# A change to a kernel

A Trainium2 kernel in raw Bass. Each change is traced through the code before it is run; then its result is given, and at the end why.

## The inputs

From the reference program:

~~~python
D_MODEL = 1024
BATCH = 1
SEQ = 256
DEPTH = 1
RET_HEADS = 8
RET_HEAD_DIM = 64
RET_WIDTH = RET_HEADS * RET_HEAD_DIM
RET_CHUNK = 128
MLA_HEADS = 8
MLA_NOPE_DIM = 64
MLA_ROPE_DIM = 32
MLA_V_DIM = 64
MLA_Q_RANK = 256
MLA_KV_RANK = 128
MLA_WIDTH = MLA_HEADS * MLA_V_DIM
MIX_WIDTH = RET_WIDTH + MLA_WIDTH
IN_WIDTH = 4 * RET_WIDTH + MLA_Q_RANK + MLA_KV_RANK + MLA_ROPE_DIM
D_FF = 2816
CONV_WIDTH = 3
Q_BLOCK = 128
ROPE_BASE = 10000.0
EPS = 1e-6
ATTN_GROUPS = ((128, 1), (512, 4), (2048, 16))
ATTN_HEADS_PER_GROUP = 8
ATTN_HEAD_DIM = 64
ATTN_BLOCK = 128
N_ATTN_HEADS = len(ATTN_GROUPS) * ATTN_HEADS_PER_GROUP
ATTN_QKV_WIDTH = 3 * N_ATTN_HEADS * ATTN_HEAD_DIM
ATTN_OUT = ATTN_HEADS_PER_GROUP * ATTN_HEAD_DIM
GLA_HEADS = 4
GLA_DK = D_MODEL // 2
GLA_DV = D_MODEL
GLA_HK = GLA_DK // GLA_HEADS
GLA_HV = GLA_DV // GLA_HEADS
GLA_GATE_RANK = 16
GLA_TAU = 16.0
GLA_CHUNK = 64
D_FF_2 = 4 * D_MODEL
N_BRANCHES = 2
D_IN = sum(_IN_SIZES)
def setup_inputs(seed=0):
    out = dict(first_inputs(seed))
    for name, value in second_inputs(seed + 1).items():
        if name != "x":
            out[name + "_2"] = value
    return out
def setup_inputs(seed=0):
    import zlib
    import numpy as np
    out = dict(_drawn_inputs(seed))
    spreads = {}
    factors = {'ret_gn_w': 5.306,
     'mla_q_norm_w': 8.0,
     'mla_kv_norm_w': 8.0,
     'ffn_norm_w': 3.346,
     'conv_b': 6.606,
     'norm1_g_2': 3.893,
     'attn_q_norm_g_2': 8.0,
     'attn_k_norm_g_2': 8.0,
     'gla_gate_bias_2': 4.11,
     'gla_out_norm_g_2': 8.0,
     'branch_gate_bias_2': 4.026,
     'norm2_g_2': 3.252}
    for name, (base, spread) in spreads.items():
        noise = np.random.default_rng([zlib.crc32(name.encode()), seed]).standard_normal(out[name].shape)
        drawn = base * np.exp(spread * noise) if base else spread * noise
        out[name] = __import__('jax').numpy.asarray(drawn.astype(out[name].dtype))
    for name, factor in factors.items():
        out[name] = (out[name] * factor).astype(out[name].dtype)
    return out
~~~

## The kernel

This version passes the check below. Parts that the changes do not touch are left out, as marked.

~~~python
from collections import namedtuple
from contextlib import ExitStack
import numpy as np
import concourse.bass as bass
from concourse import mybir
P = 128
F32 = mybir.dt.float32
F32R = mybir.dt.float32r
I32 = mybir.dt.int32
ALU = mybir.AluOpType
ACT = mybir.ActivationFunctionType
AX = mybir.AxisListType
TOKENS, D = 256, 1024
TT = TOKENS // P
KT = D // P
EPS = 1e-6
RAW, RING = 3, 4
HALF = 1024
# ... lines 19 to 22 left out
QR, KVR = 256, 128
FF1 = 2816
CH1 = FF1 // 256
AH, AG, AD = 8, 3, 64
DIL = (1, 4, 16)
GH, GK, GV = 4, 128, 256
# ... lines 29 to 31 left out
AW = AG * AH * AD
# ... lines 33 to 39 left out
VEC = {}
# ... lines 41 to 88 left out
M_R = M_ATT + 6 * AG
# ... lines 90 to 95 left out
C_OUT, C_GLA, C_ATT, C_R = 9, 11, 16, 25
# ... lines 97 to 103 left out
def slab_table(w):
    def rows(x, k0, k1, c0, c1):
        return x[k0 * P:k1 * P, c0:c1].rearrange("(k p) c -> p k c", p=P)
    def chunk(x, c0, c1):
        return [(rows(x, k, k + 4, c0, c1), 2 * (c1 - c0), 0) for k in (0, 4)]
# ... lines 109 to 111 left out
    one += [(rows(w.w_uq[0], 0, 2, 0, 768), 768, 0), (rows(w.w_ukv[0], 0, 1, 0, 1024), 512, 0)]
# ... lines 113 to 117 left out
    two += [(rows(w_in_2, 0, KT, GA0, GA0 + 16), 64, 0)]
    two += chunk(w_in_2, GV0, GV0 + 512) + chunk(w_in_2, GV0 + 512, GV0 + 1024)
    for g in range(AG):
# ... lines 121 to 124 left out
    for c in range(GG0, GG0 + 2048, 256):
        two += [(rows(w_in_2, 0, KT, c, c + 256), HALF, 256)]
    attn = [(rows(w.w_attn_branch_2[0], 0, 4, c, c + 512), HALF, 512) for c in (0, 512)]
    gla = [(rows(w.w_gla_branch_2[0], 0, KT, c, c + 256), HALF, 256) for c in (0, 256, 512, 768)]
# ... lines 129 to 138 left out
    return 0 if m == M_END - 1 or (m > M_FF2 and (m - M_FF2) % 2 == 0) else 256
SEMAPHORES = (
    "x_in first_x0 first_x1 first_x2 first_x3 first_w0 first_w1 first_w2 act_warm pe_warm ident_in pos_in consts_in vecs_in fw_in gate_up_in levels_in dil_in out_stored "
    "hi_done lo_done mm_done acc_free0 acc_free1 "
    "act_chain dve_chain pool_chain "
    "ssq inverse_rms gain_in ffn_rms ffn_row ffn_row_in ffn_scaled ffn_hi_done ffn_lo_done x_scaled x_turned h_hi_done h_lo_done x_added x_tiles tile_done "
    "trig_arg trig latent_scaled latents_turned latents_hi latents_lo "
    "uq_pe_done mla_q_ready mla_pe_turned mla_peT mla_scores mla_masked mla_exp "
    "mla_turned mla_pt mla_inverse mla_pv mla_rows mla_o mla_hi mla_lo "
    "ret_roped ret_q_turned ret_k_turned ret_qT ret_kT ret_scores ret_masked ret_o_head "
    "ret_centred ret_sq ret_y mixed_turned mixed_hi mixed_lo "
    "ffn_low ffn_summed taps tap1 gate_conv val_conv gate_silu act_ready act_hi_done act_lo_done "
# ... lines 151 to 157 stand in the diff
).split()
Semaphores = namedtuple("Semaphores", SEMAPHORES)
def two_blocks_kernel(nc, w, consts, out):
    with ExitStack() as ctx:
        def sb(name, shape, dt=F32):
            return ctx.enter_context(nc.sbuf_tensor(name, shape, dt))
        bank = ctx.enter_context(nc.psum_tensor("bank", [P, 8, 512], F32))
        raw = sb("raw", [P, RAW, 2 * HALF])
        w_hi = sb("w_hi", [P, RING, HALF], F32R)
        w_lo = sb("w_lo", [P, RING, HALF], F32R)
        h_both = sb("h_both", [P, 2, KT, TOKENS], F32R)
        a_both = sb("a_both", [P, 2, 12, TOKENS], F32R)
# ... lines 170 to 174 left out
        st = sb("stats", [P, 96])
# ... lines 176 to 178 left out
        acc_free = (s.acc_free0, s.acc_free1)
# ... lines 180 to 184 left out
        h_hi, h_lo = h_both[:, 0], h_both[:, 1]
# ... lines 186 to 210 left out
        def pair(c, width=512):
            return bank[:, 2 * (c % 2):2 * (c % 2) + 2, 0:width]
# ... lines 213 to 232 left out
        gain0 = area(17600, KT)
        xT = area(17600 + KT, KT, TOKENS)
# ... lines 235 to 266 left out
        aqT = area(14624, 4 * AG, TOKENS)
        akT = area(17696, 4 * AG, TOKENS)
        av = area(20768, TT, AW)
        asq = area(23840, TT, 512)
        dil = area(24864, 9 * P)
        go = area(5120, TT, GH * GV)
        silu_r = area(0, TT, GH * GV)
        go_squares = area(23840, GH * GV)
        gates = (area(3072, KT, TOKENS), area(7168, KT, TOKENS))
# ... lines 276 to 284 left out
        def turn(dst, src, rows=P):
            return nc.tensor.transpose(dst, src, ident[0:rows, 0:rows])
        block = ctx.enter_context(nc.Block())
        @block.sync
        def _(sp):
            def load_slab(slot, m, dst, src):
                if not isinstance(m, int) or m >= RAW:
                    sp.wait_ge(s.lo_done, m * 2 - 2 * RAW + 2)
# ... lines 293 to 301 left out
            for q in range(4):
                at = 0 if q == 0 else KT + 2 * q * TOKENS
                end = KT + 2 * (q + 1) * TOKENS
# ... lines 305 to 338 left out
            sp.wait_ge(s.mm_done, 2 * M_FF1)
# ... lines 340 to 362 left out
        def _(gp):
# ... lines 364 to 369 left out
            for n in range(2 * AG + 1):
                v = st[:, 48:64] if n < 2 * AG else st[:, 16:24]
                y, t = [heads_newton[:, i, 0:v.shape[1]] for i in range(2)]
                gp.wait_ge(s.root_guessed, n + 1)
                for step in range(3):
                    link(nc.gpsimd.tensor_tensor(t, y, y, ALU.mult))
                    link(nc.gpsimd.tensor_tensor(t, t, v, ALU.mult))
                    link(nc.gpsimd.tensor_scalar(t, t, -0.5, 1.5, ALU.mult, ALU.add))
                    if step < 2:
                        link(nc.gpsimd.tensor_tensor(y, y, t, ALU.mult))
                nc.gpsimd.tensor_tensor(v, y, t, ALU.mult).then_inc(s.root_found, 1)
        @block.tensor
        def _(pe):
# ... lines 383 to 387 left out
            def half_rows(n, width, k0, kn, lhs, accs, first, last, ready=None, i=None):
                q = n % RING
                pe.wait_ge(s.lo_done, n + 1 if i is None else i * 12 + n + 1)
                for k in range(kn):
                    if ready:
                        ready(k0 + k)
                    for a in range(TT):
                        for acc, c0, c1 in accs[a]:
                            at = k * width
                            ins = passes(acc, lhs[0][:, k0 + k, a * P:(a + 1) * P], lhs[1][:, k0 + k, a * P:(a + 1) * P],
                                         w_hi[:, q, at + c0:at + c1], w_lo[:, q, at + c0:at + c1],
                                         first and k == 0, last and k == kn - 1)
                ins.then_inc(s.mm_done, 1)
            def last_halves(n, width, ks, kn, lhs, accs, ready=None):
                pe.wait_ge(s.lo_done, n + 2)
                for a in range(TT):
                    for e in range(2):
                        q = (n + e) % RING
                        for k in range(kn):
# ... lines 407 to 409 left out
                            for acc, c0, c1 in accs[a]:
                                at = k * width
                                ins = passes(acc, l_hi, l_lo, w_hi[:, q, at + c0:at + c1], w_lo[:, q, at + c0:at + c1],
                                             False, e == 1 and k == kn - 1)
                    ins.then_inc((s.tile_done, s.mm_done)[a], a + 1)
            def chunk_rows(n, c, width, lhs, ready=None, halves=(0, 1, 2, 3), kn=2, free=None):
                if halves == LAST:
                    last_halves(n + 2, width, (4, 6), kn, lhs, [[(pair(c, width)[:, a], 0, width)] for a in range(TT)],
                                ready)
                    return
                for e in halves:
                    if e == 0:
                        pe.wait_ge(acc_free[c % 2], c // 2 if free is None else free)
                    half_rows(n + e, width, kn * e, kn, lhs, [[(pair(c, width)[:, a], 0, width)] for a in range(TT)],
                              e == 0, e == KT // kn - 1, ready)
            def half_columns(n, kn, c, dst, lhs, i=None, ready=None):
                q = n % RING
                pe.wait_ge(s.lo_done, n + 1 if i is None else i * 12 + n + 1)
                for t in range(c):
                    for k in range(kn):
# ... lines 430 to 432 left out
                        wh, wl = w_hi[:, q, at:at + P], w_lo[:, q, at:at + P]
                        ins = passes(dst[:, t * TOKENS:(t + 1) * TOKENS], wh, wl, lhs[0][:, k, :], lhs[1][:, k, :],
                                     k == 0, k == kn - 1)
                ins.then_inc(s.mm_done, 1)
            def wide_columns(n, acc, i=None, ready=None, src=h_both, ks=range(KT)):
                q = n % RING
                pe.wait_ge(s.lo_done, n + 1 if i is None else i * 12 + n + 1)
                for k in ks:
                    if ready:
                        ready(k)
                    nc.tensor.matmul(acc.rearrange("p (o t) -> p o t", o=2), w_hi[:, q, k * P:(k + 1) * P], src[:, :, k, :],
                                     start=k == 0, stop=False)
                    ins = nc.tensor.matmul(acc[:, 0:TOKENS], w_lo[:, q, k * P:(k + 1) * P], src[:, 0, k, :],
                                           start=False, stop=k == KT - 1)
                if k == KT - 1:
                    ins.then_inc(s.mm_done, 1)
            def turn_x(src, added, banks=(4, 5, 6, 7)):
                for a in range(TT):
                    added(a)
                    for k in range(KT):
# ... lines 453 to 466 left out
            h, al = (h_hi, h_lo), (a_hi, a_lo)
# ... lines 468 to 481 left out
            pe.wait_ge(s.lo_done, 12)
            for a in range(TT):
                for k in range(2):
                    q = (10 + k) % RING
                    ins = passes(bank[:, 6, a * 256:(a + 1) * 256], a_hi[:, k, a * P:(a + 1) * P],
                                 a_lo[:, k, a * P:(a + 1) * P], w_hi[:, q, 512:768], w_lo[:, q, 512:768], k == 0, k == 1)
            ins.then_inc(s.uq_pe_done, 1)
            pe.wait_ge(s.acc_free1, 1)
            for j in range(MH // 2):
                for k in range(2):
                    q = (10 + k) % RING
                    ins = passes(bank[:, 2 + j // 2, j % 2 * TOKENS:(j % 2 + 1) * TOKENS], w_hi[:, q, j * P:(j + 1) * P],
                                 w_lo[:, q, j * P:(j + 1) * P], a_hi[:, k, :], a_lo[:, k, :], k == 0, k == 1)
            ins.then_inc(s.mm_done, 2)
            pe.wait_ge(s.lo_done, 13)
            for j in range(MH // 2):
                q = 12 % RING
                ins = passes(bank[:, 4 + j // 2, j % 2 * TOKENS:(j % 2 + 1) * TOKENS], w_hi[:, q, j * P:(j + 1) * P],
                             w_lo[:, q, j * P:(j + 1) * P], a_hi[:, 2, :], a_lo[:, 2, :], True, True)
            ins.then_inc(s.mm_done, 1)
# ... lines 502 to 513 left out
            def unit(n, u, k, c, lhs, first, last):
                q = n % RING
                if u == 0:
                    pe.wait_ge(s.lo_done, n + 1)
                for a in range(TT):
                    ins = passes(out_bank(c, a) if c >= C_OUT else pair(c)[:, a], lhs[0][:, k, a * P:(a + 1) * P], lhs[1][:, k, a * P:(a + 1) * P],
                                 w_hi[:, q, u * 512:u * 512 + 512], w_lo[:, q, u * 512:u * 512 + 512], first, last)
                if u == 1:
                    ins.then_inc(s.mm_done, 1)
# ... lines 523 to 651 left out
            pe.wait_ge(s.lo_done, 32)
            for a in range(TT):
                for k in range(4):
                    q, at = (30 + k // 2) % RING, k % 2 * 512
# ... lines 656 to 658 left out
                    ins = passes(out_bank(C_OUT + 1, a), a_hi[:, k, a * P:(a + 1) * P], a_lo[:, k, a * P:(a + 1) * P],
                                 w_hi[:, q, at:at + 512], w_lo[:, q, at:at + 512], False, k == 3)
                ins.then_inc((s.tile_done, s.mm_done)[a], a + 1)
            turn_half(0, 1)
            def up_part(n, acc, ks):
                q = n % RING
                pe.wait_ge(s.lo_done, n + 1)
                for k in ks:
                    ins = passes(acc[:, 0:TOKENS], w_hi[:, q, k * P:(k + 1) * P], w_lo[:, q, k * P:(k + 1) * P],
                                 h_hi[:, k, :], h_lo[:, k, :], k == 0, k == KT - 1)
                if k == KT - 1:
                    ins.then_inc(s.mm_done, 1)
# ... lines 671 to 682 left out
            low, high = range(4), range(4, KT)
# ... lines 684 to 700 left out
            up_part(n1 + 3, bank[:, 3, :], range(KT))
            for f in range(4):
                if f % 2 == 0:
                    pe.wait_ge(s.ffn_summed, f // 2 + 1)
                up_part(n1 + 4 + f, bank[:, f, :], range(KT))
# ... lines 706 to 718 left out
            def down_tile(a, n, at, final):
                for k in range(2):
                    q = (n + k) % RING
                    if a == 0:
                        pe.wait_ge(s.lo_done, n + k + 1)
                    for acc, c0, c1 in down_banks[a]:
                        ins = passes(acc, a_hi[:, at + k, a * P:(a + 1) * P], a_lo[:, at + k, a * P:(a + 1) * P],
                                     w_hi[:, q, c0:c1], w_lo[:, q, c0:c1], False, final and k == 1)
                    if a == 1:
                        ins.then_inc(s.mm_done, 1)
                    elif final and k == 1:
                        ins.then_inc(s.tile_done, 1)
            n2 = 2 * M_IN2
# ... lines 732 to 746 left out
            for a in range(TT):
                for e in range(4):
                    q = (n2 + e) % RING
                    if a == 0:
                        pe.wait_ge(s.lo_done, n2 + e + 1)
# ... lines 752 to 755 left out
                    for k in range(2):
                        t = 2 * e + k
                        ins = passes(pair(C_GLA)[:, a], h_hi[:, t, a * P:(a + 1) * P], h_lo[:, t, a * P:(a + 1) * P],
                                     w_hi[:, q, k * 512:(k + 1) * 512], w_lo[:, q, k * 512:(k + 1) * 512], t == 0, t == KT - 1)
                    if a == 1:
                        ins.then_inc(s.mm_done, 1)
            chunk_rows(n2 + 4, C_GLA + 1, 512, h)
            pe.wait_ge(s.acc_free1, 6)
            pe.wait_ge(s.inverse_rms, 2)
            for f in range(2):
                q = (n2 + 8 + f) % RING
                pe.wait_ge(s.lo_done, n2 + 9 + f)
                for k in range(4):
                    ins = passes(bank[0:16, 2, 0:TOKENS], w_hi[:, q, k * 16:(k + 1) * 16], w_lo[:, q, k * 16:(k + 1) * 16],
                                 h_hi[:, 4 * f + k, :], h_lo[:, 4 * f + k, :], f == k == 0, f == 1 and k == 3)
                ins.then_inc(s.mm_done, 1)
# ... lines 772 to 775 left out
            chunk_rows(n2 + 10, C_GLA + 3, 512, h, halves=(0, 1))
# ... lines 777 to 783 left out
            chunk_rows(n2 + 10, C_GLA + 3, 512, h, halves=(2, 3))
# ... lines 785 to 787 left out
            chunk_rows(n2 + 14, C_GLA + 4, 512, h)
# ... lines 789 to 793 left out
            def turn_heads(t):
                nth = t // 3 * 2 + t % 3
                pe.wait_ge(s.att_scaled, nth + 1)
                if nth == 0:
                    pe.wait_ge(s.gla_kT, 1)
                else:
                    pe.wait_ge(s.att_T, nth)
                turn_tiles(4, lambda a, k: a_tok[:, t % 3, a, k * P:(k + 1) * P], s.att_turned, (6, 7))
            def level(t):
# ... lines 803 to 808 left out
                for hd in range(GH):
# ... lines 810 to 812 left out
                    else:
                        for a in range(TT):
                            at, half = (hd % 2 * 2 + a) * P, P // 2
                            if t == 1:
                                ins = nc.tensor.matmul(bank[0:half, 4 + hd // 2, at + half:at + P],
                                                       k_[:, hd, a * P:a * P + half], q_[:, hd, a * P + half:(a + 1) * P],
                                                       start=True, stop=True)
                                continue
                            for e in range(2):
                                c = a * P + e * half
                                ins = nc.tensor.matmul(bank[e * half:(e + 1) * half, 4 + hd // 2,
                                                            at + e * half:at + (e + 1) * half],
# ... lines 825 to 831 stand in the diff
                chunk_rows(n2 + 18 + 4 * t, C_ATT + t, 512, h, halves=(2, 3))
                if 1 <= t <= 9:
                    level(t - 1)
            pe.wait_ge(s.gla_taken, 9)
            pe.wait_ge(s.att_T, 2 * AG)
            for a in range(TT):
                for hd in range(GH):
                    o = bank[:, 4 + 2 * a + hd // 2, hd % 2 * GV:(hd % 2 + 1) * GV]
                    v = [gv[:, t, hd * GV:(hd + 1) * GV] for t in range(TT)]
                    if a == 1:
                        nc.tensor.matmul(o, g_cross[:, hd, :], v[0], start=True, stop=False)
                    ins = nc.tensor.matmul(o, g_in[:, hd, a, :], v[a], start=a == 0, stop=True)
                ins.then_inc(s.gla_o, 1)
            filled = [0]
            def fill(parts):
                for _ in range(parts):
                    f, part = filled[0] // 4, filled[0] % 4
                    filled[0] += 1
                    n, j = 2 * M_GATE + f, f // 2
                    if part == 0:
                        pe.wait_ge(s.lo_done, n + 1)
# ... lines 853 to 856 left out
                    acc = bank[:, 2 + j % 2, f % 2 * TOKENS:(f % 2 + 1) * TOKENS]
                    for k in (2 * part, 2 * part + 1):
                        wh, wl = w_hi[:, n % RING, k * P:(k + 1) * P], w_lo[:, n % RING, k * P:(k + 1) * P]
                        ins = passes(acc, wh, wl, h_hi[:, k, :], h_lo[:, k, :], k == 0, k == KT - 1)
                    if part == 3:
                        ins.then_inc(s.mm_done, 1)
            def att_score(v):
# ... lines 864 to 870 left out
                for g in range(AG):
# ... lines 872 to 888 left out
            def att_value(v):
# ... lines 890 to 894 left out
                n = AG * (a + 1)
# ... lines 896 to 925 left out
            def gla_branch(n, q):
                for f in range(2):
                    half_columns(n + f, KT, 1, bank[:, MIX_BANKS[q][1], f * TOKENS:(f + 1) * TOKENS], go_both)
# ... lines 929 to 949 left out
            pe.wait_ge(s.lo_done, 2 * M_OUT2 + 8)
            for a in range(TT):
                for k in range(4):
                    if a == 1 and k == 3:
                        turn_last(0)
                    q, at = (2 * M_OUT2 + 6 + k // 2) % RING, k % 2 * 512
                    ins = passes(pair(C_OUT2 + 1)[:, a], h_hi[:, 4 + k, a * P:(a + 1) * P], h_lo[:, 4 + k, a * P:(a + 1) * P],
                                 w_hi[:, q, at:at + 512], w_lo[:, q, at:at + 512], False, k == 3)
                ins.then_inc((s.tile_done, s.mm_done)[a], a + 1)
            low, high, n3 = range(4), range(4, KT), 2 * M_FF2
# ... lines 960 to 987 left out
        def _(act):
# ... lines 989 to 993 left out
            def split_hi(n, size, cols, i=None):
# ... lines 995 to 1000 left out
                if i is not None or n >= RING:
                    act.wait_ge(s.mm_done, n - RING + 1 if i is None else i * 12 + n - RING + 1)
                dst = w_hi[:, n % RING, 0:size]
# ... lines 1004 to 1010 left out
            def evacuate(dst, src, c, mm, func=ACT.Copy, rms=None):
                act.wait_ge(s.mm_done, mm)
                if rms is None:
                    ins = nc.scalar.activation(dst, src, func)
                else:
                    for a in range(TT):
                        ins = nc.scalar.activation(dst[:, a], src[:, a], func, scale=st[:, rms + a:rms + a + 1])
                ins.then_inc(acc_free[c % 2], 1)
            def mean_squares():
                for a in range(TT):
                    ins = nc.scalar.activation(xn[:, a, :], x[:, a, :], ACT.Square, scale=D ** -0.5,
                                               accum_out=st[:, a:a + 1])
                ins.then_inc(s.ssq, 1)
            def turned_hi(dst, at, count, turned, before, gain, done, banks=(4, 5, 6, 7)):
                for k in range(count):
                    if k % 2 == 0:
                        act.wait_ge(turned, before + k // 2 + 1)
                    ins = nc.scalar.activation(dst[:, at + k, :], bank[:, banks[k // 2], k % 2 * 256:k % 2 * 256 + 256],
                                               ACT.Copy, scale=gain(k))
# ... lines 1030 to 1034 left out
            for q in range(4):
                if q > 0:
                    act.wait_ge(first_x[q], 16)
                    for k in (2 * q, 2 * q + 1):
                        ins = nc.scalar.activation(h_hi[:, k, :], xT[:, k, :], ACT.Copy, scale=gain0[:, k:k + 1])
# ... lines 1040 to 1048 left out
            evacuate(proj[:, :, 2048:2464], pair(0, 416), 0, 4, rms=2)
            act.wait_ge(s.acc_free0, 1)
            for a in range(TT):
                nc.scalar.activation(xn[:, a, 0:QR], proj[:, a, 2048:2304], ACT.Square, scale=QR ** -0.5,
                                     accum_out=st[:, 4 + a:5 + a])
            for a in range(TT):
                ins = nc.scalar.activation(xn[:, a, QR:QR + KVR], proj[:, a, 2304:2432], ACT.Square,
                                           scale=KVR ** -0.5, accum_out=st[:, 6 + a:7 + a])
            ins.then_inc(s.ssq, 1)
            hi(9, 10, 11)
            evacuate(proj[:, :, 0:512], pair(1), 1, 8, rms=2)
# ... lines 1060 to 1066 left out
            act.wait_ge(s.mm_done, 12)
            nc.scalar.activation(flat(mqT), flat(bank[:, 2:4, :]), ACT.Copy, scale=-QK ** -0.5).then_inc(s.acc_free0, 1)
            hi(15)
            evacuate(flat(mkT), flat(bank[:, 4:6, :]), 5, 13)
            evacuate(v_tok, bank[:, 6:8, :], 6, 14)
            hi(16)
            act.wait_ge(s.mla_pe_turned, 1)
            nc.scalar.activation(flat(qpT), bank[:, 2, :], ACT.Copy, scale=-QK ** -0.5)
            nc.scalar.copy(kpT, bank[:, 3, 0:TOKENS]).then_inc(s.mla_peT, 1)
            hi(17, 18)
            def weights(j):
                for e in range(2):
                    hd = 2 * j + e
                    act.wait_ge(s.mla_masked, hd + 1)
                    for a in range(TT):
                        row = sT[:, j % 2, e, 0:P] if a == 0 else sT[:, j % 2, e, P:3 * P]
                        at = 2 * hd + a
                        ins = nc.scalar.activation(row, row, ACT.Exp, scale=-1.0, bias=st[:, 16 + at:17 + at],
# ... lines 1085 to 1100 left out
            evacuate(proj[:, :, 512:1024], pair(2), 2, 16, rms=2)
# ... lines 1102 to 1113 left out
            evacuate(proj[:, :, 1024:1536], pair(7), 7, 20, rms=2)
# ... lines 1115 to 1132 left out
            evacuate(proj[:, :, 1536:2048], pair(8), 8, 24, ACT.Silu, rms=2)
# ... lines 1134 to 1136 left out
            nc.scalar.activation(xn[:, :, 0:512], proj[:, :, 0:512], ACT.Square, scale=RD ** -0.5).then_inc(s.ret_sq, 1)
# ... lines 1138 to 1140 left out
            def half_squares(a, half):
                cols, at = slice(half * 512, half * 512 + 512), a + 10 * half
                return nc.scalar.activation(squares[:, 2 * a + half, :], x[:, a, cols], ACT.Square, scale=D ** -0.5,
                                            accum_out=st[:, at:at + 1])
            def ffn_hi(a, half):
                act.wait_ge(s.x_turned, 2 * half + a + 1)
                nc.scalar.copy(h_hi[:, 4 * half:4 * half + 4, a * P:(a + 1) * P],
# ... lines 1148 to 1168 left out
            def taps(j, e, v):
                for f in range(2):
                    t = 22 * v + f
                    bias, scale = VEC["conv_b"][0] + t, CW2 + t
                    ins = nc.scalar.activation(
# ... lines 1174 to 1176 left out
                        scale=vec[:, bass.ds(j * 2 + scale, 1)] if not isinstance(j, int) else
                        vec[:, 2 * j + scale:2 * j + scale + 1])
                ins.then_inc(s.taps, 1)
            def up_copy(e, v, mm):
                act.wait_ge(s.mm_done, mm)
                nc.scalar.copy(up1[:, v, e, :].rearrange("p (f t) -> p f t", f=2),
                               bank[:, 2 * v:2 * v + 2, TOKENS:2 * TOKENS]).then_inc(s.ffn_low, 1)
            def ff1_chunk(j, e, mm, split1, split2, split3):
# ... lines 1185 to 1195 left out
                nc.scalar.activation(silu1[:, e, :], conv[:, 0, e, :], ACT.Silu).then_inc(s.gate_silu, 1)
# ... lines 1197 to 1215 left out
            def silu(chunk, e):
                act.wait_ge(s.gate_conv, chunk + 1)
                nc.scalar.activation(silu1[:, e, :], conv[:, 0, e, :], ACT.Silu).then_inc(s.gate_silu, 1)
# ... lines 1219 to 1240 left out
            n2 = 2 * M_IN2
            def in2_hi(a, half):
                act.wait_ge(s.x_turned, 4 + 2 * a + half + 1)
                for k in range(4):
                    t = 4 * half + k
                    ins = nc.scalar.activation(h_hi[:, t, a * P:(a + 1) * P], bank[:, 4 * a + half, k * P:(k + 1) * P], ACT.Copy,
                                               scale=column("norm1_g_2", t))
                ins.then_inc(s.h_hi_done, 1)
            hi(n2, n2 + 1)
            in2_hi(0, 0)
            in2_hi(0, 1)
            hi(n2 + 2, n2 + 3)
# ... lines 1253 to 1255 left out
            hi(*range(n2 + 4, n2 + 8))
# ... lines 1257 to 1259 left out
            evacuate(gqk[:, 0], pair(C_GLA), C_GLA, n2 + 4, rms=8)
            hi(n2 + 8, n2 + 9, n2 + 10, n2 + 11)
            evacuate(gqk[:, 1], pair(C_GLA + 1), C_GLA + 1, n2 + 8, rms=8)
            hi(*range(n2 + 12, n2 + 16))
            act.wait_ge(s.gla_turned, 2)
            nc.scalar.activation(gqT.rearrange("p (b h) t -> p b (h t)", b=2), bank[:, 4:6, :], ACT.Copy,
                                 scale=GK ** -0.5).then_inc(s.gla_qT, 1)
# ... lines 1267 to 1271 left out
            hi(n2 + 16, n2 + 17)
            evacuate(gv[:, :, 0:512], pair(C_GLA + 3), C_GLA + 3, n2 + 14, rms=8)
            act.wait_ge(s.gla_z, 1)
            link(nc.scalar.activation(soft, z, ACT.Abs))
            link(nc.scalar.activation(soft, soft, ACT.Exp, scale=-1.0))
            hi(n2 + 18)
            nc.scalar.activation(soft, soft, ACT.Ln, bias=1.0).then_inc(s.gla_soft, 1)
            hi(n2 + 19, n2 + 20, n2 + 21)
            evacuate(gv[:, :, 512:1024], pair(C_GLA + 4), C_GLA + 4, n2 + 18, rms=8)
            def level_decay(t):
                act.wait_ge(s.gla_diff, t + 1)
                nc.scalar.activation(z, z, ACT.Exp, scale=1.0 / 16).then_inc(s.gla_e, 1)
            def heads_out(t):
                nth = t // 3 * 2 + t % 3
                act.wait_ge(s.att_turned, 2 * nth + 2)
                dst = (aqT, akT)[t % 3][:, t // 3 * 4:t // 3 * 4 + 4, :]
                nc.scalar.activation(dst.rearrange("p (b k) t -> p b (k t)", b=2), bank[:, 6:8, :], ACT.Copy,
                                     scale=column(("attn_q_norm_g_2", "attn_k_norm_g_2")[t % 3])).then_inc(s.att_T, 1)
            for t in range(3 * AG + 2):
                n = n2 + 18 + 4 * t
                hi(n + 4, n + 5)
                if 2 <= t < 3 * AG + 2 and (t - 2) % 3 < 2:
                    heads_out(t - 2)
# ... lines 1295 to 1302 stand in the diff
                    if part < 2:
                        nth = 2 * g + part
                        c = C_ATT + t
                        act.wait_ge(acc_free[c % 2], c // 2 + 1)
                        if nth >= 1:
                            act.wait_ge(s.att_ms, nth)
                        nc.scalar.activation(asq, a_tok[:, part], ACT.Square, scale=AD ** -0.5).then_inc(
                            s.att_squared, 1)
                if t <= LEVELS:
                    level_decay(t)
            for a in range(TT):
                act.wait_ge(s.gla_o, a + 1)
                nc.scalar.copy(go[:, a, :], flat(bank[:, 4 + 2 * a:6 + 2 * a, :])).then_inc(s.gla_go, 1)
            def square_heads(a):
# ... lines 1317 to 1319 left out
                for hd in range(GH):
                    at = 16 + GH * a + hd
                    ins = nc.scalar.activation(go_squares[:, hd * GV:(hd + 1) * GV], go[:, a, hd * GV:(hd + 1) * GV],
                                               ACT.Square, scale=GV ** -0.5, accum_out=st[:, at:at + 1])
                if a == 1:
                    ins.then_inc(s.gla_ssq, 1)
            def gate(g):
                act.wait_ge(s.gate_free, 2 * g + 2)
                for k in range(4 * g, 4 * g + 4):
                    out_ = gates[k // KT][:, k % KT, :]
# ... lines 1330 to 1342 left out
            for v in range(AH):
                for u in (2 * v, 2 * v + 1):
                    keys = AG * (v // 4 + 1) * P
                    act.wait_ge(s.att_masked, u + 1)
                    nc.scalar.activation(p[:, u % 2, 0:keys], p[:, u % 2, 0:keys], ACT.Exp, scale=-1.0,
# ... lines 1348 to 1364 left out
            def mixed_hi(q):
                act.wait_ge(s.mix_ready, q + 1)
                nc.scalar.copy(flat(h_hi[:, 2 * q:2 * q + 2, :]), mix[:, 0, q % 2, :]).then_inc(s.mix_hi, 1)
# ... lines 1368 to 1386 left out
            def last_hi(a):
                act.wait_ge(s.x_turned, 11 + a)
                for k in range(4):
                    ins = nc.scalar.activation(h2_hi[:, 4 + k, a * P:(a + 1) * P], bank[:, 6 + a, k * P:(k + 1) * P], ACT.Copy,
                                               scale=column("norm2_g_2", 4 + k))
# ... lines 1392 to 1398 left out
            def ff2_chunk(j, e, mm, split1, split2):
                act.wait_ge(s.mm_done, mm)
# ... lines 1401 to 1404 left out
                nc.scalar.copy(flat(h_hi[:, 2 * e:2 * e + 2, :]), square2[:, e, :]).then_inc(s.up_hi, 1)
# ... lines 1406 to 1419 left out
        def _(dve):
# ... lines 1421 to 1425 left out
            def lo(*ns, i=None):
                for n in ns:
                    _, size, cols = table[n // 2] if n // 2 in table else (None, HALF, ffn_columns(n // 2))
                    dve.wait_ge(s.hi_done, n + 1 if i is None else i * 12 + n + 1)
                    dst, h = w_lo[:, n % RING, 0:size], w_hi[:, n % RING, 0:size].bitcast(F32)
# ... lines 1431 to 1433 left out
                    nc.vector.tensor_tensor(dst, raw_half(n // 2 % RAW, n % 2, size, cols), h, ALU.subtract).then_inc(
                        s.lo_done, 1)
            def root_guess(v, src, y, t):
                link(nc.vector.tensor_scalar(v, src, EPS, None, ALU.add))
                link(nc.vector.tensor_scalar(t.bitcast(I32), v.bitcast(I32), 1, None, ALU.arith_shift_right))
                return nc.vector.tensor_scalar(y.bitcast(I32), t.bitcast(I32), -1, ROOT_GUESS, ALU.mult, ALU.add)
            def inverse_root(v, src=None, done=None, count=None):
# ... lines 1441 to 1443 left out
                for step in range(3):
                    link(nc.vector.scalar_tensor_tensor(t, y, -0.5, v, ALU.mult, ALU.mult))
                    link(nc.vector.tensor_tensor(t, t, y, ALU.mult))
                    ins = nc.vector.scalar_tensor_tensor(y if step < 2 else v, t, 1.5, y, ALU.add, ALU.mult)
# ... lines 1448 to 1461 left out
            def rotate(t, heads, width, lane, a):
# ... lines 1463 to 1472 left out
                return nc.vector.tensor_tensor(x2, x2, t1, ALU.add)
            nc.vector.memset(warm, 0.0).then_inc(s.pe_warm, 1)
            nc.vector.memset(st[:, 94:95], 0.0).then_inc(s.act_warm, 1)
            for q in range(4):
                if q == 0:
                    dve.wait_ge(s.first_x0, 16)
                    for k in range(2):
                        ins = nc.vector.tensor_scalar(h_hi[:, k, :], xT[:, k, :], gain0[:, k:k + 1], None, ALU.mult)
# ... lines 1481 to 1483 left out
                for k in (2 * q, 2 * q + 1):
                    ins = nc.vector.scalar_tensor_tensor(h_lo[:, k, :], xT[:, k, :], gain0[:, k:k + 1],
                                                         h_hi[:, k, :].bitcast(F32), ALU.mult, ALU.subtract)
# ... lines 1487 to 1490 left out
            nc.vector.tensor_tensor(vec[:, n1g:n1g + KT], vec[:, n1g:n1g + KT], vec[:, fn:fn + KT], ALU.mult)
# ... lines 1492 to 1500 left out
            for t, turn_ in enumerate((0.25, 0.0)):
                ins = nc.vector.tensor_scalar(turns[:, t], angle[:, t], 0.15915494309189535, turn_, ALU.mult, ALU.add)
            link(ins)
            link(nc.vector.tensor_scalar(turns_f, turns_f, MAGIC, None, ALU.add))
            link(nc.vector.tensor_scalar(turns_f, turns_f, MAGIC, None, ALU.subtract))
            for part in TWO_PI:
                link(nc.vector.scalar_tensor_tensor(angle_f, turns_f, -part, angle_f, ALU.mult, ALU.add))
            link(nc.vector.tensor_scalar(angle[:, 0], angle[:, 0], 1.5707963267948966, None, ALU.add))
# ... lines 1509 to 1541 left out
            def masked_scores(j):
# ... lines 1543 to 1547 left out
                for e in range(2):
                    for a in range(TT):
                        at, cols = 16 + 4 * j + 2 * e + a, slice(0, P) if a == 0 else slice(P, 3 * P)
                        ins = nc.vector.tensor_tensor_reduce(sT[:, j % 2, e, cols], bank[:, 4 + e, cols], causal[:, cols],
                                                             1.0, FAR, ALU.add, ALU.min, st[:, at:at + 1])
# ... lines 1553 to 1608 left out
            for r in range(2):
# ... lines 1610 to 1613 left out
                link(nc.vector.tensor_reduce(st[:, 48:64].rearrange("p (a h) -> p a h", a=2)[:, :, 4 * r:4 * r + 4],
                                             summed[r], AX.X, ALU.add))
            link(nc.vector.tensor_scalar(st[:, 48:64], st[:, 48:64], -1.0 / RD, None, ALU.mult))
            for r in range(2):
                ins = nc.vector.tensor_tensor(oh[:, :, 4 * r:4 * r + 4, :], summed[r],
                                              mean[:, :, 4 * r:4 * r + 4].to_broadcast([P, TT, 4, RD]), ALU.add)
# ... lines 1620 to 1624 left out
            link(nc.vector.tensor_reduce(st[:, 64:80].rearrange("p (a h) -> p a h", a=2),
                                         xn[:, :, 0:512].rearrange("p a (h c) -> p a h c", c=RD), AX.X, ALU.add))
# ... lines 1627 to 1634 left out
            def add_chunk(c, first, mm):
                dve.wait_ge(s.mm_done, mm)
                xc = x[:, :, 512 * (c - first):512 * (c - first) + 512]
                nc.vector.tensor_tensor(xc, pair(c), xc, ALU.add).then_inc(acc_free[c % 2], 1)
            def add_tile(c, first, a, count, done):
                dve.wait_ge((s.tile_done, s.mm_done)[a], count)
                xc = x[:, a, 512 * (c - first):512 * (c - first) + 512]
                nc.vector.tensor_tensor(xc, out_bank(c, a) if first == C_OUT else pair(c)[:, a], xc, ALU.add).then_inc(done, 1)
            def gained(a, half):
                cols = slice(half * 512, half * 512 + 512)
                nc.vector.tensor_tensor(xn[:, a, cols], x[:, a, cols], gain_row[:, cols], ALU.mult).then_inc(s.x_scaled, 1)
            def ffn_lo(a, half):
                dve.wait_ge(s.h_hi_done, 3 + 2 * half + a + 1)
                ks, ts = slice(4 * half, 4 * half + 4), slice(a * P, (a + 1) * P)
                nc.vector.tensor_tensor(h_lo[:, ks, ts], bank[:, 4 + 2 * a + half, :].rearrange("p (k t) -> p k t", t=P),
                                        h_hi[:, ks, ts].bitcast(F32), ALU.subtract).then_inc(s.h_lo_done, 1)
            lo(32)
            dve.wait_ge(s.mm_done, 30)
            nc.vector.tensor_tensor(x[:, :, 0:512], bank[:, 0:2], x[:, :, 0:512], ALU.add).then_inc(s.acc_free0, 1)
# ... lines 1654 to 1670 left out
            link(nc.vector.tensor_tensor(st[:, 2:4], st[:, 0:2], st[:, 10:12], ALU.add))
            inverse_root(st[:, 2:4], None, s.ffn_rms, 1)
            lo(35, 36)
            rows = rms_row.rearrange("p (a o t) -> p a o t", a=TT, o=1)
            def rescale(half):
                nc.vector.tensor_tensor(scaled[:, half].rearrange("p a (k t) -> p a k t", t=P),
                                        bank[:, 4 + half:8:2].rearrange("p a (k t) -> p a k t", t=P),
                                        rows.to_broadcast([P, TT, 4, P]), ALU.mult).then_inc(s.ffn_scaled, 1)
# ... lines 1679 to 1686 left out
            def up_sum(j, e, v):
                if isinstance(j, int) and j < 2:
                    dve.wait_ge(s.mm_done, 2 * M_FF1 + 4 * j + 2 * v + 2)
# ... lines 1690 to 1696 left out
                nc.vector.tensor_tensor(u, bank[:, 2 * v:2 * v + 2, 0:TOKENS], u, ALU.add).then_inc(s.ffn_summed, 1)
            def convolve(j, e, v):
                dve.wait_ge(s.taps, j * 2 + v + 1)
                for f in range(2):
                    u, y = up1[:, v, e, f * 256:f * 256 + 256], conv[:, v, e, f * 256:f * 256 + 256]
                    ins = nc.vector.scalar_tensor_tensor(y[:, 1:256], u[:, 0:255], tap(j, CW1 + 22 * v + f), y[:, 1:256],
                                                         ALU.mult, ALU.add)
                ins.then_inc(s.tap1, 1)
                dve.wait_ge(s.tap1, j * 2 + v + 1)
                for f in range(2):
                    u, y = up1[:, v, e, f * 256:f * 256 + 256], conv[:, v, e, f * 256:f * 256 + 256]
                    ins = nc.vector.scalar_tensor_tensor(y[:, 2:256], u[:, 0:254], tap(j, CW0 + 22 * v + f), y[:, 2:256],
                                                         ALU.mult, ALU.add)
# ... lines 1710 to 1767 left out
            n2 = 2 * M_IN2
            def add_down(nth, mm, done, inverse_ms=None, tiles=range(TT)):
                for a in tiles:
                    dve.wait_ge((s.tile_done, s.mm_done)[a], (nth, mm)[a])
                    y = flat(bank[:, 4 + 2 * a:6 + 2 * a, :])
                    if inverse_ms is None:
                        ins = nc.vector.tensor_tensor(x[:, a, :], y, x[:, a, :], ALU.add)
                    else:
                        ins = nc.vector.scalar_tensor_tensor(x[:, a, :], y, inverse_ms[a], x[:, a, :], ALU.mult, ALU.add)
                    ins.then_inc(done, 1)
            def in2_lo(a, half):
                dve.wait_ge(s.h_hi_done, 7 + 2 * a + half + 1)
                for k in range(4):
                    t = 4 * half + k
                    ins = nc.vector.scalar_tensor_tensor(
                        h_lo[:, t, a * P:(a + 1) * P], bank[:, 4 * a + half, k * P:(k + 1) * P], column("norm1_g_2", t),
                        h_hi[:, t, a * P:(a + 1) * P].bitcast(F32), ALU.mult, ALU.subtract)
                ins.then_inc(s.h_lo_done, 1)
            add_down(2, 2 * M_IN2, s.x_tiles, tiles=(0,))
            lo(n2, n2 + 1)
# ... lines 1788 to 1790 left out
            lo(n2 + 2, n2 + 3)
# ... lines 1792 to 1797 left out
            for a in range(TT):
                lo(n2 + 4 + a)
                ins = nc.vector.scalar_tensor_tensor(x[:, a, :], x[:, a, :], st[:, 2 + a:3 + a], fw, ALU.mult, ALU.mult)
            ins.then_inc(s.x_added, 1)
            lo(n2 + 6, n2 + 7)
# ... lines 1803 to 1805 left out
            lo(*range(n2 + 8, n2 + 12))
# ... lines 1807 to 1811 left out
            lo(*range(n2 + 12, n2 + 18))
# ... lines 1813 to 1815 left out
            lo(n2 + 18, n2 + 19)
            dve.wait_ge(s.gla_soft, 1)
            link(nc.vector.scalar_tensor_tensor(z, z, 0.0, soft, ALU.min, ALU.subtract))
            link(nc.vector.tensor_tensor_scan(run, resets, z, 0.0, ALU.mult, ALU.add))
            lo(n2 + 20, n2 + 21)
# ... lines 1821 to 1833 left out
            def over_rms(t):
                dve.wait_ge(s.root_found, 2 * (t // 3) + t % 3 + 1)
# ... lines 1836 to 1839 left out
                ins.then_inc(s.att_scaled, 1)
            dve.wait_ge(s.levels_in, 16)
            for t in range(3 * AG + 2):
                n = n2 + 18 + 4 * t
# ... lines 1844 to 1848 left out
                if 1 <= t <= 3 * AG and (t - 1) % 3 < 2:
# ... lines 1850 to 1855 left out
                heads = t < 3 * AG and t % 3 < 2
                if heads:
                    nth = 2 * (t // 3) + t % 3
                    if nth >= 1:
                        dve.wait_ge(s.att_scaled, nth)
                    dve.wait_ge(s.att_squared, nth + 1)
                    v = st[:, 48:64].rearrange("p (a h) -> p a h", a=2)
                    nc.vector.tensor_reduce(v, asq.rearrange("p a (h c) -> p a h c", c=AD), AX.X,
                                            ALU.add).then_inc(s.att_ms, 1)
                    dve.wait_ge(s.att_ms, nth + 1)
                    v = st[:, 48:64]
                    root_guess(v, v, heads_newton[:, 0], heads_newton[:, 1]).then_inc(s.root_guessed, 1)
# ... lines 1868 to 1877 left out
            def att_norm(u):
                dve.wait_ge(s.att_exp, u + 1)
                total, keys = st[:, 80 + u:81 + u], AG * (u // AH + 1) * P
                link(nc.vector.reciprocal(total, total))
                nc.vector.tensor_scalar(p[:, u % 2, 0:keys], p[:, u % 2, 0:keys], total, None, ALU.mult).then_inc(
                    s.att_normed, 1)
            def out_lo(a):
                dve.wait_ge(s.oa_hi, a + 1)
                nc.vector.tensor_tensor(a_lo[:, 0:4, a * P:(a + 1) * P], bank[:, 7, :].rearrange("p (k t) -> p k t", k=4),
                                        a_hi[:, 0:4, a * P:(a + 1) * P].bitcast(F32), ALU.subtract).then_inc(s.oa_lo, 1)
            def gate_scaled(j):
                dve.wait_ge(s.mm_done, 2 * M_GATE + 2 * j + 2)
                nc.vector.tensor_tensor(gates[j // 4][:, j % 4 * 2:j % 4 * 2 + 2, :],
# ... lines 1891 to 1896 stand in the diff
                a = v // 4
                keys = AG * (a + 1) * P
                dve.wait_ge(s.att_scores, v + 1)
                if v >= 1:
                    dve.wait_ge(s.att_turnedp, 2 * v if v <= 4 else AH + 4 * (v - 4))
                for e in range(2):
                    u = 2 * v + e
                    nc.vector.tensor_tensor_reduce(p[:, e, 0:keys], flat(bank[:, 4 * e:4 * e + 2, :])[:, 0:keys],
                                                   dil[:, 3 * P * a:3 * P * a + keys], 1.0, FAR, ALU.add, ALU.min,
                                                   st[:, 32 + u:33 + u]).then_inc(s.att_masked, 1)
                att_norm(2 * v)
                att_norm(2 * v + 1)
                if v >= 1:
                    lo(n + 2 * v - 1)
                if v >= 5:
                    gate_scaled(v - 1)
                if v == 4:
                    out_lo(0)
                if v == 2:
                    dve.wait_ge(s.gla_ssq, 1)
                    root_guess(st[:, 16:24], st[:, 16:24], heads_newton[:, 0, 0:8], heads_newton[:, 1, 0:8]).then_inc(
# ... lines 1918 to 1925 stand in the diff
                        ins = nc.vector.scalar_tensor_tensor(go[:, r, cols], go[:, r, cols], st[:, 16 + at:17 + at],
                                                             silu_r[:, r, cols], ALU.mult, ALU.mult)
                    if v == 6:
                        ins.then_inc(s.gla_ready, 1)
                if v + 1 < AH:
                    lo(n + 2 * v)
                if v < 4:
                    gate_scaled(v)
            turned_lo(a_lo, a_hi, 4, 4, s.go_hi, 0, lambda k: column("gla_out_norm_g_2", k % 2), s.go_lo)
            turned_lo(a_lo, a_hi, 8, 4, s.go_hi, 2, lambda k: column("gla_out_norm_g_2", k % 2), s.go_lo, (0, 1))
            gate_scaled(7)
            lo(n + 14, n + 15)
            out_lo(1)
            n = 2 * M_BR
            def mixed(q, mm):
                dve.wait_ge(s.mm_done, mm)
# ... lines 1942 to 1947 left out
                nc.vector.tensor_tensor(mix[:, 0, q % 2, :], mix[:, 0, q % 2, :], mix[:, 1, q % 2, :],
                                        ALU.add).then_inc(s.mix_ready, 1)
                dve.wait_ge(s.mix_hi, q + 1)
                nc.vector.tensor_tensor(flat(h_lo[:, 2 * q:2 * q + 2, :]), mix[:, 0, q % 2, :],
                                        flat(h_hi[:, 2 * q:2 * q + 2, :]).bitcast(F32), ALU.subtract).then_inc(s.mix_lo, 1)
# ... lines 1953 to 1980 left out
            link(nc.vector.tensor_scalar(st[:, 2:4], st[:, 0:2], EPS, None, ALU.add))
            nc.vector.reciprocal(st[:, 2:4], st[:, 2:4])
            def ff2_chunk(j, e, split1, split2):
                dve.wait_ge(s.up_low, j + 1)
                u = up2[:, e, :].rearrange("p (f t) -> p f t", f=2)
                nc.vector.tensor_tensor(u, first_up(j)[:, :, 0:TOKENS], u, ALU.add).then_inc(s.up_summed, 1)
# ... lines 1987 to 1991 left out
                nc.vector.tensor_tensor(flat(h_lo[:, 2 * e:2 * e + 2, :]), square2[:, e, :],
                                        flat(h_hi[:, 2 * e:2 * e + 2, :]).bitcast(F32), ALU.subtract).then_inc(
# ... lines 1994 to 2007 left out
def kernel(**inputs):
# ... lines 2009 to 2016 left out
    turned = np.asarray(inputs["x"])[0].T.reshape(KT, P, TOKENS).transpose(1, 0, 2).reshape(P, KT * TOKENS)
# ... lines 2018 to 2021 left out
    laid_out = {"ffn_norm_row": np.asarray(inputs["ffn_norm_w"]).reshape(-1), "w_uq": parted(uq), "w_ukv": parted(ukv), "x_turned": np.concatenate([vectors["attn_norm_w"].reshape(KT, P).T, turned], axis=1),
# ... lines 2023 to 2034 left out
~~~

## The check

Each version is built for the chip and then run in the instruction-level simulator with its race detector on. The run must end, and the outputs must be finite and agree with the reference within bounds. A version can fail by a data race, a semaphore race, a deadlock, NaN or inf, wrong values, a read of memory that it has not written, or a refusal by the build. The simulator fills memory that was never written with NaN and refuses most reads of bytes that still belong to an earlier tile.

## Change 1, to the kernel above

~~~diff
--- before.py
+++ after.py
@@ -151,7 +151,7 @@
     "gla_turned gla_qT gla_kT pa_done row_done row_taken gla_logits gla_z  gla_soft gla_diff "
     "gla_e gla_qe gla_level gla_taken gla_o gla_go gla_ssq gla_ready gate_free gate_done "
     "go_turned go_hi go_lo "
-    "att_squared att_ms root_guessed root_found att_scaled att_turned att_T "
+    "att_squared att_ms root_guessed root_found r_low r_summed r_ready att_scaled att_turned att_T "
     "att_scores att_masked att_exp att_normed att_turnedp att_pt att_pv oa_hi oa_lo "
     "mix_taken mix_ready mix_hi mix_lo "
     "up_low up_summed up_square up_hi up_lo"
@@ -825,7 +825,26 @@
                                                        k_[:, hd, c:c + half], q_[:, hd, c:c + half],
                                                        start=True, stop=True)
                 ins.then_inc(s.gla_level, 1)
+            def row_tiles(n, c):
+                pe.wait_ge(acc_free[c % 2], c // 2)
+                pe.wait_ge(s.att_T, 2 * AG)
+                for k in range(KT):
+                    q, at = (n + k // 2) % RING, k % 2 * 512
+                    pe.wait_ge(s.lo_done, n + k // 2 + 1)
+                    for a in range(TT):
+                        tok = slice(a * P, (a + 1) * P)
+                        for l_, r_, start, stop in ((h_hi, w_hi, k == 0, False), (h_hi, w_lo, False, False),
+                                                    (h_lo, w_hi, False, k == KT - 1)):
+                            for e in range(2):
+                                rows = slice(e * P // 2, (e + 1) * P // 2)
+                                acc = pair(c)[:, a] if e == 0 else bank[:, 6 + a, :]
+                                ins = nc.tensor.matmul(acc, l_[rows, k, tok], r_[rows, q, at:at + 512], start=start, stop=stop)
+                    if k % 2 == 1:
+                        ins.then_inc(s.mm_done, 1)
             for t in range(3 * AG + 2):
+                if t > 3 * AG:
+                    row_tiles(n2 + 18 + 4 * t, C_ATT + t)
+                    break
                 chunk_rows(n2 + 18 + 4 * t, C_ATT + t, 512, h, halves=(0, 1))
                 if 2 <= t < 3 * AG + 2 and (t - 2) % 3 < 2:
                     turn_heads(t - 2)
@@ -1295,8 +1314,14 @@
                 hi(n + 6, n + 7)
                 g, part = t // 3, t % 3
                 if t >= 3 * AG:
-                    at = 512 * (t - 3 * AG)
-                    evacuate(silu_r[:, :, at:at + 512], pair(C_ATT + t), C_ATT + t, n + 4, ACT.Silu, rms=8)
+                    at, c = 512 * (t - 3 * AG), C_ATT + t
+                    if t == 3 * AG:
+                        evacuate(silu_r[:, :, at:at + 512], pair(c), c, n + 4, ACT.Silu, rms=8)
+                    else:
+                        act.wait_ge(s.r_summed, 1)
+                        for a in range(TT):
+                            ins = nc.scalar.activation(silu_r[:, a, at:at + 512], asq[:, a], ACT.Silu, scale=st[:, 8 + a:9 + a])
+                        ins.then_inc(s.r_ready, 1)
                 else:
                     dst = av[:, :, g * 512:g * 512 + 512] if part == 2 else a_tok[:, part]
                     evacuate(dst, pair(C_ATT + t), C_ATT + t, n + 4, rms=8)
@@ -1891,6 +1916,11 @@
                                         bank[:, 2 + j % 2, :].rearrange("p (k t) -> p k t", k=2),
                                         r_row.rearrange("p (o t) -> p o t", o=1).to_broadcast([P, 2, TOKENS]),
                                         ALU.mult).then_inc(s.gate_free, 1)
+            c = C_ATT + 3 * AG + 1
+            dve.wait_ge(s.mm_done, n2 + 18 + 4 * (3 * AG + 1) + 4)
+            nc.vector.tensor_copy(asq, bank[:, 6:8, :]).then_inc(s.r_low, 1)
+            dve.wait_ge(s.r_low, 1)
+            nc.vector.tensor_tensor(asq, pair(c), asq, ALU.add).then_inc(s.r_summed, 1)
             dve.wait_ge(s.dil_in, 16)
             n = 2 * M_GATE + 4
             for v in range(AH):
@@ -1918,8 +1948,8 @@
                         s.root_guessed, 1)
                 if v == 3:
                     dve.wait_ge(s.root_found, 2 * AG + 1)
-                    for c in (C_R, C_R + 1):
-                        dve.wait_ge(acc_free[c % 2], c // 2 + 1)
+                    dve.wait_ge(acc_free[C_R % 2], C_R // 2 + 1)
+                    dve.wait_ge(s.r_ready, 1)
                 if 3 <= v < 7:
                     for at in (2 * v - 6, 2 * v - 5):
                         r, cols = at // GH, slice(at % GH * GV, at % GH * GV + GV)
~~~

### Trace

1. Hunks in order.
 - Hunk 1 adds semaphores r_low, r_summed, r_ready.
 - Hunk 2 adds PE `row_tiles` and uses it in place of `chunk_rows` at t = 10. It touches w_hi/w_lo ring slots, h_hi/h_lo, `pair(c)` and `bank[:, 6 + a, :]`, and the counts acc_free, att_T, lo_done and mm_done.
 - Hunk 3 changes ACT at t = 10: Silu reads `asq` instead of `pair(c)`, waits r_summed, increments r_ready, and no longer increments acc_free.
 - Hunk 4 adds two DVE instructions: a copy of banks 6:8 into `asq`, then an add of `pair(c)`.
 - Hunk 5 changes DVE at v == 3: the wait for C_R + 1 becomes a wait on r_ready.

2. Names and counts. SEMAPHORES is a split string, so the three new names exist. AG = 3, so t runs 0..10. Only t = 10 exceeds 3*AG = 9. There c = 16 + 10 = 26, an even value, so `pair(26)` is banks 0 and 1 and acc_free[0] is acc_free0.

3. Does the `break` drop other work? At t = 10 the old body would test `(t - 2) % 3 < 2`; 8 % 3 = 2, so turn_heads was not called. `1 <= t <= 9` is false, so level was not called either. Nothing besides the two chunk_rows calls is lost. The break is harmless.

4. `row_tiles(n, 26)` by hand.
 - It waits for acc_free0 >= 13. Thirteen increments come before chunk 26, the last from chunk 24's evacuation, and `chunk_rows` would ask for the same `c // 2`.
 - It waits for att_T >= 6. The last turn_heads is at t = 9 with argument 7, nth = 7//3*2 + 1 = 5, and ACT's heads_out(7) increments att_T to 6 at its t = 9. So the earlier reads of banks 6 and 7 are finished.
 - k = 0: slot n % 4, at = 0, lo_done n+1. k = 1: same slot, at = 512, then mm_done + 1. k = 4: slot (n+2) % 4. k = 7: slot (n+3) % 4, at = 512, lo_done n+4, fourth mm_done increment.
 - The old call gave four increments as well, so later mm_done constants hold.

5. Are the operands legal? Each matmul has K = 64, rows 0:64 or 64:128 on both operands, 128 stationary columns and 512 fp32 output columns, one bank. For e = 0 the output is bank 0 or 1, for e = 1 bank 6 or 7. The Trainium skill's PSUM page says two TensorE writes from different row tiles into one bank collide. Here the two row tiles always write different banks, for both a. At a = 0 the pair is 0 and 6, at a = 1 it is 1 and 7. Crossing a also works: bank 6 only ever receives rows 64:128. That suspicion closes on `acc = pair(c)[:, a] if e == 0 else bank[:, 6 + a, :]`.

6. Start flags. For each bank the first matmul at k = 0 is h_hi × w_hi with start True, and the rest add. Each bank has one open group. The last, at k = 7 with h_lo × w_hi, has stop True. The sum of both halves is the full contraction, with the same three products in the high/low split.

7. ACT at t = 10. `hi(n + 7)` needs mm_done >= n+4, where `n` = n2+58; slot index n+7 gives n+7-4+1 = n+4. PE reaches that without ACT's work at t = 10. ACT then waits r_summed >= 1, which comes from DVE. DVE's new lines wait for mm_done >= n2+18+40+4 = n2+62, the same number, with no dependence on r_ready. DVE's earlier loop lines are partly left out, so whether it needs a later level_decay cannot be read. PE's levels end at level(8), at t = 9, which leaves no visible need for a decay after t = 10. No visible cycle.

8. `asq` bytes. area(23840, TT, 512) ends at 24864, where `dil` begins. Its last old writer is the ACT Square for nth = 5, and DVE reads it under `att_squared` >= 6 before the new copy. `go_squares` shares 23840, but ACT writes it after its wait for r_summed, which covers DVE's copy and add. The copy and add are ordered by `dve.wait_ge(s.r_low, 1)`. The add has one PSUM input, `pair(c)`, and one SBUF input, which is allowed. The fp32 `asq` is read with the scale st[:, 8+a], as `rms=8` would give.

9. Who releases banks 6 and 7 after the copy? New reader on DVE: `nc.vector.tensor_copy(asq, bank[:, 6:8, :]).then_inc(s.r_low, 1)`. After `row_tiles` PE falls straight out of the loop to printed lines:
 `pe.wait_ge(s.gla_taken, 9)`
 `pe.wait_ge(s.att_T, 2 * AG)`
 `for a in range(TT): ... o = bank[:, 4 + 2 * a + hd // 2, ...]`.
 At a = 0 this is banks 4 and 5. At a = 1 it is bank 6 for hd 0, 1 and bank 7 for hd 2, 3, with `start=True` on the g_cross matmul. These overwrite the very partial sums that the copy must read.

10. Could either wait cover the copy? att_T = 6 was already reached before row_tiles. gla_taken counts nine level results, the last issued by PE at t = 9. GpSimd has no PSUM access by the Trainium skill's PSUM page, and the printed ACT loop never increments gla_taken. The direct taker of the PSUM results is therefore DVE code before the inserted lines, in left-out lines. Even if the count came through another engine, it could not wait for r_low: r_low is waited on only by DVE itself, and r_summed only by ACT. ACT's r_ready goes only to DVE at v == 3. No count arriving at PE before the a = 1 matmuls descends from the copy.

11. Timing. PE's last row_tiles matmul releases DVE through mm_done. PE then needs only a few a = 0 matmuls before it writes bank 6, while DVE reads 1024 columns per partition from PSUM. The read and write are unordered on every schedule. The two engines also touch the same bank and quadrant, which the PSUM page calls PSUM_COLLISION. The old code kept t = 10's sums in banks 0 and 1 only, so gla_o had no such reader in 6 and 7.

12. Banks 0 and 1, read by DVE's add. ACT copies `go` after its r_summed wait, so gla_go descends from the add; whether att_score waits on gla_go or on acc_free0 lies in left-out lines. acc_free0 now reaches 13 instead of 14 at this point. A left-out wait for 14, or a later even chunk waiting for its `c // 2`, would stall. The printed lines do not give such a value, so this stays a possible second fault. It would come after gla_o's writes in PE order.

13. Hunk 5: acc_free[1] with C_R = 25 gives 25//2+1 = 13, from evacuating chunk 25. r_ready covers the second half of silu_r. This closes.

14. Ranking. The certain fault is the unordered pair: DVE's read of banks 6:8 against PE's gla_o write at a = 1. The missing acc_free0 increment could hang later but rests on unseen waits. Wrong go or silu values would follow only if the race went unreported. The forecast is a data race on PSUM banks 6 and 7.

Verdict before the run: it fails with a data race (chance of passing: 4 in 100).

### Result

The version failed with a data race.

~~~text
PsumBankConflict: PSUM bank conflict (core 0): DVE READ(bank) and the earlier PE WRITE(bank) both use PSUM bank 6, partitions 0-31, and nothing orders them: the earlier instruction is PE instruction #2659 and engine DVE is only synchronized with PE instructions through #2652.
Prior Instruction I-3238 :  PE Matmult out=[dt.float32@bank_set+3328:[[4096, 128], [1, 256]]] in=[dt.float32@arena_set+3328:[[26016, 128], [1, 256]], dt.float32@arena_set+10368:[[26016, 128], [1, 128]]] start_tensor_calc=True stop_tensor_calc=False tile_size=(128, 128) tile_position=(0, 0) 
Current Instruction I-7266 : DVE TensorCopy wait:S[mm_done]>=160 out=[dt.float32@arena_set+23840:[[26016, 128], [1, 1024]]] in=[dt.float32@bank_set+3072:[[4096, 128], [1, 1024]]]  update:S[r_low]++1
~~~

## Trying a fix

Step 9: PE #2659 is the g_cross matmul for hd 1 (bank 6, a = 1); DVE's copy is ordered only through #2652, mm_done 160. PE must wait for r_low. Step 12 found the related slip: acc_free0 stays at 13, so its fourteenth increment is restored.

~~~diff
--- before.py
+++ after.py
@@ -152,5 +152,5 @@
     "gla_e gla_qe gla_level gla_taken gla_o gla_go gla_ssq gla_ready gate_free gate_done "
     "go_turned go_hi go_lo "
-    "att_squared att_ms root_guessed root_found r_low r_summed r_ready att_scaled att_turned att_T "
+    "att_squared att_ms root_guessed root_found r_low r_summed att_scaled att_turned att_T "
     "att_scores att_masked att_exp att_normed att_turnedp att_pt att_pv oa_hi oa_lo "
     "mix_taken mix_ready mix_hi mix_lo "
@@ -855,4 +855,6 @@
             pe.wait_ge(s.att_T, 2 * AG)
             for a in range(TT):
+                if a == 1:
+                    pe.wait_ge(s.r_low, 1)
                 for hd in range(GH):
                     o = bank[:, 4 + 2 * a + hd // 2, hd % 2 * GV:(hd % 2 + 1) * GV]
@@ -1322,5 +1324,5 @@
                         for a in range(TT):
                             ins = nc.scalar.activation(silu_r[:, a, at:at + 512], asq[:, a], ACT.Silu, scale=st[:, 8 + a:9 + a])
-                        ins.then_inc(s.r_ready, 1)
+                        ins.then_inc(acc_free[c % 2], 1)
                 else:
                     dst = av[:, :, g * 512:g * 512 + 512] if part == 2 else a_tok[:, part]
@@ -1949,6 +1951,6 @@
                 if v == 3:
                     dve.wait_ge(s.root_found, 2 * AG + 1)
-                    dve.wait_ge(acc_free[C_R % 2], C_R // 2 + 1)
-                    dve.wait_ge(s.r_ready, 1)
+                    for c in (C_R, C_R + 1):
+                        dve.wait_ge(acc_free[c % 2], c // 2 + 1)
                 if 3 <= v < 7:
                     for at in (2 * v - 6, 2 * v - 5):
~~~

The r_low wait puts every a = 1 write of banks 6 and 7 after the copy. The message shows DVE reaching that copy without gla_o, so no cycle is expected. ACT's Silu again brings acc_free0 to 14 after r_summed, and DVE waits for that count at v == 3. The remaining risk is the reuse of banks 0 and 1, or of asq, in left-out lines. Chance of passing: 85 in 100.

The patched version passed the check.

The pass confirms that the wait on `r_low` removes the reported conflict; the patched version was not run on a chip. The patch cures the fault. It keeps the row tiles and leaves the a = 0 matmuls free to run beside DVE's copy. A wait before the `for a` loop would also do, but would hold a = 0 too. The `acc_free` hunks were not run alone; whether any left-out wait needs that count is not shown.

## Why change 1 failed

The deciding rule is the check's own: accesses to one PSUM bank and quadrant by two engines must be ordered. The Trainium skill's PSUM page says the same by bank and quadrant. Before the change, chunk 26 lay only in banks 0 and 1, so its sums gave banks 6 and 7 no reader between ACT's reads, which `att_T` covers, and the `gla_o` writes at a = 1. A chip is exposed too: overlap raises PSUM_COLLISION and spoils reads, and a later read takes overwritten sums.

The trace in hindsight. The forecast was right. Steps 9 and 10 decided it and hold, by naming the a = 1 writes and finding no wait that descends from the copy; step 11 drew the outcome. Step 10's taker of the level results and step 12's stall rest on left-out lines. The result does not settle step 12. The patched version restores the missing count, since ACT's Silu increments `acc_free[c % 2]` again; whether the failing one would have stalled is not run.

To carry over. When a change parks partial sums in additional PSUM banks, look for the next access of those banks by another engine and check that it is ordered after the new reader, by a wait at that access or earlier in its queue, since the old waits were placed for the old readers.
